# Closing phase of the expert value sum: five tiles in the blocked tail instead of four, the last tile in buffers of its own

A Trainium2 kernel in raw Bass, reviewed for correctness before it was run.

## The reference

~~~python
import math
import jax
import jax.numpy as jnp
from jax import lax
import numpy as np
D_MODEL = 1024
BATCH = 1
SEQ = 512
DEPTH = 1
DIFF_HEADS = 4
DIFF_HD = 64
DIFF_VD = 2 * DIFF_HD
DIL_PATTERNS = ((128, 1), (512, 4), (2048, 16))
N_DIL_GROUPS = len(DIL_PATTERNS)
DIL_HEADS = 4
DIL_HD = 64
REL_BUCKETS = 32
REL_MAX_DIST = 2048
N_ATTN_HEADS = DIFF_HEADS + N_DIL_GROUPS * DIL_HEADS
PEER_HEADS = 8
PEER_NKEYS = 128
PEER_TOPK = 16
PEER_DKEY = 128
N_EXPERTS = PEER_NKEYS * PEER_NKEYS
Q_BLOCK = 128
TOKEN_BLOCK = 128
ALPHA = (2.0 * DEPTH) ** 0.25
BETA = (8.0 * DEPTH) ** -0.25
LN_EPS = 1e-5
SUBLN_EPS = 1e-5
DIFF_QK_W = DIFF_HEADS * 2 * DIFF_HD
DIFF_V_W = DIFF_HEADS * DIFF_VD
DIL_W = N_DIL_GROUPS * DIL_HEADS * DIL_HD
DIL_OUT_W = DIL_HEADS * DIL_HD
OFF_DQ = 0
OFF_DK = OFF_DQ + DIFF_QK_W
OFF_DV = OFF_DK + DIFF_QK_W
OFF_LQ = OFF_DV + DIFF_V_W
OFF_LK = OFF_LQ + DIL_W
OFF_LV = OFF_LK + DIL_W
OFF_GA = OFF_LV + DIL_W
OFF_GB = OFF_GA + D_MODEL
IN_COLS = OFF_GB + D_MODEL
kernel_name = 'hybrid_diffattn_dilated_peer_deepnorm'
def layer_norm(x, g, b):
    xf = x.astype(jnp.float32)
    mu = jnp.mean(xf, axis=-1, keepdims=True)
    var = jnp.mean(jnp.square(xf - mu), axis=-1, keepdims=True)
    return ((xf - mu) * lax.rsqrt(var + LN_EPS) * g + b).astype(x.dtype)
def rel_bucket(dist):
    n = jnp.maximum(dist, 0)
    max_exact = REL_BUCKETS // 2
    nf = jnp.maximum(n, 1).astype(jnp.float32)
    large = max_exact + (jnp.log(nf / max_exact) / math.log(REL_MAX_DIST / max_exact)
                         * (REL_BUCKETS - max_exact)).astype(jnp.int32)
    large = jnp.minimum(large, REL_BUCKETS - 1)
    return jnp.where(n < max_exact, n, large)
def diff_attention(q, k, v, lam, lam_init, bias_dist, subln_g):
    B, S, H = q.shape[0], q.shape[1], q.shape[2]
    nb = S // Q_BLOCK
    qb = jnp.moveaxis(q.reshape(B, nb, Q_BLOCK, H, 2, DIFF_HD), 1, 0)
    kpos = jnp.arange(S)
    scale = DIFF_HD ** -0.5
    def block(args):
        qi, i = args
        qpos = i * Q_BLOCK + jnp.arange(Q_BLOCK)
        dist = qpos[:, None] - kpos[None, :]
        bias = jnp.moveaxis(jnp.take(bias_dist, jnp.clip(dist, 0, S - 1), axis=0), -1, 0)
        logits = jnp.einsum('bqhcd,bkhcd->bchqk', qi, k).astype(jnp.float32) * scale
        logits = logits + bias.astype(jnp.float32)[None, None]
        logits = jnp.where(dist >= 0, logits, -jnp.inf)
        p = jax.nn.softmax(logits, axis=-1)
        attn = p[:, 0] - lam * p[:, 1]
        return jnp.einsum('bhqk,bkhe->bqhe', attn.astype(v.dtype), v)
    out = lax.map(block, (qb, jnp.arange(nb)))
    out = jnp.moveaxis(out, 0, 1).reshape(B, S, H, DIFF_VD).astype(jnp.float32)
    out = out * lax.rsqrt(jnp.mean(jnp.square(out), axis=-1, keepdims=True) + SUBLN_EPS)
    out = out * subln_g * (1.0 - lam_init)
    return out.reshape(B, S, H * DIFF_VD)
def dilated_group(q, k, v, window, dilation, bias_h):
    B, S, H, dh = q.shape
    n_off = window // dilation + 1
    offs = jnp.arange(n_off) * dilation
    bias = jnp.take(bias_h, rel_bucket(offs), axis=0).astype(jnp.float32)
    kp = jnp.pad(k, ((0, 0), (window, 0), (0, 0), (0, 0)))
    vp = jnp.pad(v, ((0, 0), (window, 0), (0, 0), (0, 0)))
    nb = S // Q_BLOCK
    qb = jnp.moveaxis(q.reshape(B, nb, Q_BLOCK, H, dh), 1, 0)
    scale = dh ** -0.5
    def block(args):
        qi, i = args
        qpos = i * Q_BLOCK + jnp.arange(Q_BLOCK)
        kpos = qpos[:, None] - offs[None, :]
        kg = jnp.take(kp, kpos + window, axis=1)
        vg = jnp.take(vp, kpos + window, axis=1)
        logits = jnp.einsum('bqhd,bqjhd->bhqj', qi, kg).astype(jnp.float32) * scale
        logits = logits + bias.T[None, :, None, :]
        logits = jnp.where(kpos >= 0, logits, -jnp.inf)
        lse = jax.nn.logsumexp(logits, axis=-1)
        p = jnp.exp(logits - lse[..., None])
        o = jnp.einsum('bhqj,bqjhd->bqhd', p, vg.astype(jnp.float32))
        return o, lse
    o, lse = lax.map(block, (qb, jnp.arange(nb)))
    o = jnp.moveaxis(o, 0, 1).reshape(B, S, H, dh)
    lse = jnp.transpose(lse, (1, 0, 3, 2)).reshape(B, S, H)
    return o, lse
def dilated_attention(q, k, v, rel_bias_dil):
    B, S = q.shape[0], q.shape[1]
    outs, lses = [], []
    for g, (window, dilation) in enumerate(DIL_PATTERNS):
        o, lse = dilated_group(q[:, :, g], k[:, :, g], v[:, :, g], window, dilation,
                               rel_bias_dil[:, g * DIL_HEADS:(g + 1) * DIL_HEADS])
        outs.append(o)
        lses.append(lse)
    o_all = jnp.stack(outs, axis=2)
    w = jax.nn.softmax(jnp.stack(lses, axis=2), axis=2)
    out = jnp.sum(w[..., None] * o_all, axis=2)
    return out.reshape(B, S, DIL_OUT_W)
def peer(x, w_q, sub_keys, u, v):
    B, S, D = x.shape
    T = B * S
    xt = x.reshape(T // TOKEN_BLOCK, TOKEN_BLOCK, D)
    def block(xb):
        qb = (xb @ w_q).reshape(TOKEN_BLOCK, PEER_HEADS, 2, PEER_DKEY)
        s = jnp.einsum('thcd,hcnd->thcn', qb, sub_keys).astype(jnp.float32)
        s_top, i_top = lax.top_k(s, PEER_TOPK)
        cand = s_top[:, :, 0, :, None] + s_top[:, :, 1, None, :]
        cand_idx = i_top[:, :, 0, :, None] * PEER_NKEYS + i_top[:, :, 1, None, :]
        cand = cand.reshape(TOKEN_BLOCK, PEER_HEADS, PEER_TOPK * PEER_TOPK)
        cand_idx = cand_idx.reshape(TOKEN_BLOCK, PEER_HEADS, PEER_TOPK * PEER_TOPK)
        best, pos = lax.top_k(cand, PEER_TOPK)
        eidx = jnp.take_along_axis(cand_idx, pos, axis=-1)
        g = jax.nn.softmax(best, axis=-1)
        ug = jnp.take(u, eidx, axis=0)
        vg = jnp.take(v, eidx, axis=0)
        h = jax.nn.gelu(jnp.einsum('td,thkd->thk', xb, ug).astype(jnp.float32), approximate=False)
        return jnp.einsum('thk,thkd->td', (g * h).astype(x.dtype), vg)
    return lax.map(block, xt).reshape(B, S, D)
def setup_inputs(seed: int = 0) -> dict:
    key = jax.random.key(seed)
    ks = jax.random.split(key, 16)
    f32 = jnp.float32
    L = DEPTH
    x = jax.random.normal(ks[0], (BATCH, SEQ, D_MODEL), f32)
    col_scale = jnp.ones((IN_COLS,), f32).at[OFF_DV:OFF_LQ].set(BETA).at[OFF_LV:OFF_GA].set(BETA)
    w_in = jax.random.normal(ks[1], (L, D_MODEL, IN_COLS), f32) * D_MODEL ** -0.5 * col_scale
    diff_lambda = jax.random.normal(ks[2], (L, 4, DIFF_HD), f32) * 0.1
    diff_subln_g = 1.0 + 0.02 * jax.random.normal(ks[3], (L, DIFF_VD), f32)
    w_branch_diff = jax.random.normal(ks[4], (L, DIFF_V_W, D_MODEL), f32) * DIFF_V_W ** -0.5
    w_branch_dil = jax.random.normal(ks[5], (L, DIL_OUT_W, D_MODEL), f32) * DIL_OUT_W ** -0.5
    w_out = jax.random.normal(ks[6], (L, D_MODEL, D_MODEL), f32) * D_MODEL ** -0.5 * BETA
    ln1_g = 1.0 + 0.02 * jax.random.normal(ks[7], (L, D_MODEL), f32)
    ln1_b = 0.02 * jax.random.normal(ks[8], (L, D_MODEL), f32)
    peer_wq = jax.random.normal(ks[9], (L, D_MODEL, PEER_HEADS * 2 * PEER_DKEY), f32) * D_MODEL ** -0.5
    peer_keys = jax.random.normal(ks[10], (L, PEER_HEADS, 2, PEER_NKEYS, PEER_DKEY), f32) * PEER_DKEY ** -0.5
    peer_u = jax.random.normal(ks[11], (L, N_EXPERTS, D_MODEL), f32) * D_MODEL ** -0.5
    peer_v = jax.random.normal(ks[12], (L, N_EXPERTS, D_MODEL), f32) * BETA
    ln2_g = 1.0 + 0.02 * jax.random.normal(ks[13], (L, D_MODEL), f32)
    ln2_b = 0.02 * jax.random.normal(ks[14], (L, D_MODEL), f32)
    rel_bias = 0.2 * jax.random.normal(ks[15], (REL_BUCKETS, N_ATTN_HEADS), f32)
    return {'x': x, 'w_in': w_in, 'diff_lambda': diff_lambda, 'diff_subln_g': diff_subln_g,
            'w_branch_diff': w_branch_diff, 'w_branch_dil': w_branch_dil, 'w_out': w_out,
            'ln1_g': ln1_g, 'ln1_b': ln1_b, 'peer_wq': peer_wq, 'peer_keys': peer_keys,
            'peer_u': peer_u, 'peer_v': peer_v, 'ln2_g': ln2_g, 'ln2_b': ln2_b,
            'rel_bias': rel_bias}
def reference(x, w_in, diff_lambda, diff_subln_g, w_branch_diff, w_branch_dil, w_out,
              ln1_g, ln1_b, peer_wq, peer_keys, peer_u, peer_v, ln2_g, ln2_b, rel_bias):
    B, S, D = x.shape
    bias_dist = jnp.take(rel_bias, rel_bucket(jnp.arange(S)), axis=0)
    for l in range(DEPTH):
        lam_init = 0.8 - 0.6 * math.exp(-0.3 * l)
        lp = diff_lambda[l].astype(jnp.float32)
        lam = jnp.exp(jnp.sum(lp[0] * lp[1])) - jnp.exp(jnp.sum(lp[2] * lp[3])) + lam_init
        h = x @ w_in[l]
        dq = h[..., OFF_DQ:OFF_DK].reshape(B, S, DIFF_HEADS, 2, DIFF_HD)
        dk = h[..., OFF_DK:OFF_DV].reshape(B, S, DIFF_HEADS, 2, DIFF_HD)
        dv = h[..., OFF_DV:OFF_LQ].reshape(B, S, DIFF_HEADS, DIFF_VD)
        lq = h[..., OFF_LQ:OFF_LK].reshape(B, S, N_DIL_GROUPS, DIL_HEADS, DIL_HD)
        lk = h[..., OFF_LK:OFF_LV].reshape(B, S, N_DIL_GROUPS, DIL_HEADS, DIL_HD)
        lv = h[..., OFF_LV:OFF_GA].reshape(B, S, N_DIL_GROUPS, DIL_HEADS, DIL_HD)
        gate_a = jax.nn.sigmoid(h[..., OFF_GA:OFF_GB])
        gate_b = jax.nn.sigmoid(h[..., OFF_GB:IN_COLS])
        y_a = diff_attention(dq, dk, dv, lam, lam_init, bias_dist[:, :DIFF_HEADS],
                             diff_subln_g[l]).astype(x.dtype)
        y_b = dilated_attention(lq, lk, lv, rel_bias[:, DIFF_HEADS:]).astype(x.dtype)
        mixed = (gate_a * (y_a @ w_branch_diff[l]) + gate_b * (y_b @ w_branch_dil[l])) @ w_out[l]
        x = layer_norm(ALPHA * x + mixed, ln1_g[l], ln1_b[l])
        ffn = peer(x, peer_wq[l], peer_keys[l], peer_u[l], peer_v[l])
        x = layer_norm(ALPHA * x + ffn, ln2_g[l], ln2_b[l])
    return x
_drawn_inputs = setup_inputs
def setup_inputs(seed=0):
    import zlib
    import numpy as np
    out = dict(_drawn_inputs(seed))
    spreads = {}
    factors = {'diff_subln_g': 3.127, 'ln2_g': 2.741, 'ln2_b': 2.874}
    for name, (base, spread) in spreads.items():
        noise = np.random.default_rng([zlib.crc32(name.encode()), seed]).standard_normal(out[name].shape)
        drawn = base * np.exp(spread * noise) if base else spread * noise
        out[name] = jnp.asarray(drawn.astype(out[name].dtype))
    for name, factor in factors.items():
        out[name] = (out[name] * factor).astype(out[name].dtype)
    return out
~~~

## The kernel before

This version passed the check below.

Parts that the change does not touch are left out, as marked.

~~~python
import math
from contextlib import ExitStack
import numpy as np
import concourse.bass as bass
from concourse import mybir
F32 = mybir.dt.float32
F32R = mybir.dt.float32r
BF16 = mybir.dt.bfloat16
F16 = mybir.dt.float16
U32 = mybir.dt.uint32
ALU = mybir.AluOpType
ACT = mybir.ActivationFunctionType
AX = mybir.AxisListType.X
P = 128
S, D = 512, 1024
KD = D // P
TC = S // P
HEADS, HD = 4, 64
ALPHA = 2.0 ** 0.25
EPS = 1e-5
LAM_INIT = 0.8 - 0.6
SCALE = HD ** -0.5
PAD = -1e30
LOWEST = -3e38
GC = 2048
N_DIL, N_DIFF, N_GATE = 9, 6, 8
N_BR, N_WO, N_WQ = 4, 4, 8
G_DIFF = N_DIL
G_GATE = G_DIFF + N_DIFF
G_BR = G_GATE + N_GATE
G_WO = G_BR + N_BR
G_WQ = G_WO + N_WO
N_EARLY = 2
WARM = 14
G_U = G_WQ + N_WQ - N_EARLY
EARLY_TILES = 2 * N_EARLY
DVE_LOWS = (1, G_WO, G_WO + 3)
NT = 128
PARTS = KD
SCORES, STATS = 3, 4
PH, TOPK = 8, 16
ROWS = [TOPK // (i + 1) for i in range(TOPK)]
CAND = sum(ROWS)
STARTS = [sum(ROWS[:i]) for i in range(TOPK)]
GT = P
DT = S - GT
DC = DT // P
NG = P
UVB = 5
SETS, SET = 12, 32
NQ = DT // 4
QS = SET // 4
NB = DT // 8
W_SCALE = 2.0 ** 15
FIRST_FUSED = 88
FUSED = NT - FIRST_FUSED
LAG = 4
POOL_ONLY = 38
EXP_0 = 18
EXP_REST = 37
NORM_STEP = 41
PICKS_TILE = 40
PICKS_STEP = 44
HOT0, HOT1 = 46, 82
HOT_LEAD = 2
GL_FIRST, GL_SECOND = 87, 91
LN2_STEP = 225
FIRST_NORM = (248, 249, 250, 252)
GATHER_TILE = 26
SEL_PARTS = 6
SUM_STEPS = [37, 39, 42, 44] + [83 + i * 87 // 38 for i in range(38)] + [172 + i * 78 // 22 for i in range(22)]
assert len(SUM_STEPS) == len(set(SUM_STEPS)) == NG // 2
def expert_order():
    seq = [("u", n) for n in range(FIRST_FUSED)]
    for i in range(FUSED):
        seq.append(("u", FIRST_FUSED + i))
        if i >= LAG:
            seq.append(("v", i - LAG))
    return seq + [("v", p) for p in range(FUSED - LAG, NT)]
SEQ = expert_order()
U_POS = [SEQ.index(("u", n)) for n in range(NT)]
V_POS = [SEQ.index(("v", p)) for p in range(NT)]
def v_tile(p):
    return (FIRST_FUSED + p) % NT
PRODUCT_STEP = []
# ... lines 86 to 90 left out
BAND = 2 * P
BAND_COLS = BAND + 3
BW = BAND_COLS + 2 * P + 3
# ... lines 94 to 107 left out
def program(nc, a):
    es = ExitStack()
    with es:
# ... lines 111 to 119 left out
        class Region:
            def __init__(self, size):
                self.base, self.size = at["top"], size
                at["top"] += size
                self.at = self.base
            def phase(self, offset=0):
                self.at = self.base + offset
            def buf(self, name, shape, dt=F32):
# ... lines 128 to 173 left out
        subg = r1.buf("subg", [P, P])
        r2.phase()
        yahi = r2.buf("yahi", [P, HEADS, S], F32R)
        yalo = r2.buf("yalo", [P, HEADS, S], F32R)
        r3.phase()
        mixa = r3.buf("mixa", [P, 2, S])
        arena = Region(0)
        arena.base, arena.size = r1.base, r1.size + r2.size + r3.size
        arena.phase()
        acc = arena.buf("acc", [P, D])
        eidx = arena.buf("eidx", [P, NG], U32)
        wg = arena.buf("wg", [P, NG])
        hd = arena.buf("hd", [P, NG])
        hgel = arena.buf("hgel", [P, NG])
        hout = arena.buf("hout", [P, 4, DT])
        at_uv = arena.at - arena.base
        uvb = arena.buf("uvb", [P, UVB, 2 * D])
        at_work = arena.at - arena.base
        arena.phase(at_uv)
        keys = arena.buf("keys", [P, 16, P])
        qT = arena.buf("qT", [P, 2, S])
        ln1g = arena.buf("ln1g", [P, D])
        ln1b = arena.buf("ln1b", [P, D])
        tmp128 = arena.buf("tmp128", [P, 2, P])
        cst = arena.buf("cst", [P, 3, TOPK - 1])
        assert arena.at <= arena.base + at_work
        assert arena.at <= r3.base, "mixa is in use when these are loaded"
        qhi = arena.buf("qhi", [P, N_EARLY, GC], F32R)
        qlo = arena.buf("qlo", [P, N_EARLY, GC], F32R)
        assert arena.at <= arena.base + 71168, "the first keys' values lie behind"
        arena.phase(0)
        qraw0 = arena.buf("qraw0", [P, GC])
        r3.phase(16384)
        qraw1 = r3.buf("qraw1", [P, GC])
        qraw = (qraw0, qraw1)
        arena.phase(at_work)
        pickT = arena.buf("pickT", [P, 4, DT], F16)
        iota2 = arena.buf("iota2", [P, P, 2], F16)
        e2 = arena.buf("e2", [P, 2, 4, P, 2], F16)
# ... lines 213 to 233 left out
        assert arena.at <= arena.base + arena.size
        arena.phase(at_work)
        hl = arena.buf("hl", [P, 2, 4, DT])
        gl = arena.buf("gl", [P, 2, SETS, 4, SET])
        af = arena.buf("af", [P, 4, DT])
        ahi = arena.buf("ahi", [P, 4, DT], F32R)
        alo = arena.buf("alo", [P, 4, DT], F32R)
        ln2g = arena.buf("ln2g", [P, D])
        ln2b = arena.buf("ln2b", [P, D])
        bank = [es.enter_context(nc.psum_tensor(f"bank{b}", [P, S], F32)) for b in range(8)]
        def q_bank(n):
            return bank[n] if n < EARLY_TILES else bank[n % 2]
        def s_bank(n):
            return bank[4 + n] if n < EARLY_TILES else bank[2 + n % 4]
        def g_bank(q):
            return bank[q % 4]
        raw4, whi4, wlo4 = [t[:, :, :].rearrange("p a (b c) -> p (a b) c", b=2) for t in (raw, whi, wlo)]
        def slot4(n):
            return (n + 2) % 4
        h_dram = nc.dram_tensor("h_scratch", [FIRST_FUSED // 4, P, 4, DT], F32, kind="Internal").ap()
        g_dram = nc.dram_tensor("g_scratch", [NT // 4, P, SETS, 4, SET], F32, kind="Internal").ap()
        def sem(name):
            return es.enter_context(nc.semaphore(name))
        raw_in = [sem("raw_in0"), sem("raw_in1")]
        hi_done, lo_done, lo_dve = sem("hi_done"), sem("lo_done"), sem("lo_dve")
        first_in = [sem(f"first_in{i}") for i in range(3)]
        first_hi, first_lo = sem("first_hi"), sem("first_lo")
        second_hi, second_lo = sem("second_hi"), sem("second_lo")
        xt_in = [sem(f"xt_in{i}") for i in range(4)]
        x_in, x_split_hi, x_split_lo = sem("x_in"), sem("x_split_hi"), sem("x_split_lo")
        perm_hi, perm_lo = sem("perm_hi"), sem("perm_lo")
        bias_l_in, bias_d_in, consts_in, lam_loaded = sem("bias_l_in"), sem("bias_d_in"), sem("consts_in"), sem("lam_loaded")
        id_steps, iota_done = sem("id_steps"), sem("iota_done")
        proj_done, proj_out = sem("proj_done"), sem("proj_out")
        gate_done = sem("gate_done")
# ... lines 269 to 298 left out
        def wait_low(engine, s):
            if s < POOL_ONLY:
                engine.wait_ge(low_pool, s + 1)
            else:
                engine.wait_ge(low_dve, s + 1 - POOL_ONLY)
        def wait_group(engine, g):
            if g in DVE_LOWS:
# ... lines 306 to 310 left out
        UNITS = DIFF0 + HEADS * TC
        SLOTS = UNITS + 3
        FRONT, HEAD_START = (0, 15, 28), 5
# ... lines 314 to 324 left out
        LATE_GATES = range(2 * G_GATE + 2 * N_GATE - 4, 2 * G_GATE + 2 * N_GATE)
# ... lines 326 to 344 left out
        def _(sp):
            def weights(g, src, cols=GC):
                if g >= 2:
                    wait_group(sp, g - 2)
# ... lines 349 to 351 left out
            for i in range(4):
                cols = slice(i * GC // 4, (i + 1) * GC // 4)
                sp.dma_start(raw[:, 0, cols], a["w_in"][0][:, cols]).then_inc(first_in[i] if i < 3 else raw_in[0], 16)
                sp.dma_start(xn[:, i, :], a["x_t"][:, i * D:(i + 1) * D]).then_inc(xt_in[i], 16)
            sp.dma_start(raw[:, 1, :], a["w_in"][1]).then_inc(raw_in[1], 16)
# ... lines 357 to 370 left out
            for g in range(G_BR, G_WO):
                weights(g, a["w_br"][g - G_BR], 6 * 256).then_inc(raw_in[g % 2], 16)
            for g in range(G_WO, G_WQ):
                if g == G_WQ - 1:
                    sp.wait_ge(mix_lo, KD)
                    for i in range(N_EARLY):
                        sp.dma_start(qraw[i][:, :], a["w_q"][i]).then_inc(early_in[i], 16)
                weights(g, a["w_out"][:, 2 * (g - G_WO):2 * (g - G_WO) + 2, :].rearrange("p k n -> p (k n)")).then_inc(raw_in[g % 2], 16)
            sp.dma_start(ln1g[:, :], a["ln1_g"].partition_broadcast(P)).then_inc(ln_in, 16)
            sp.dma_start(ln1b[:, :], a["ln1_b"].partition_broadcast(P)).then_inc(ln_in, 16)
            sp.dma_start(keys[:, :, :], a["keys"]).then_inc(keys_in, 16)
            sp.dma_start(cst[:, :, :], a["cst"].partition_broadcast(P)).then_inc(keys_in, 16)
            for g in range(G_WQ, G_U):
                weights(g, a["w_q"][g - G_WQ + N_EARLY]).then_inc(raw_in[g % 2], 16)
            def tile_load(s):
                if s >= 4:
                    wait_low(sp, s - 4)
                else:
                    wait_group(sp, G_U - 2 + s // 2)
                kind, n = SEQ[s]
                src = a["u"][n] if kind == "u" else a["uv"][v_tile(n) * P:(v_tile(n) + 1) * P, D:2 * D]
                sp.dma_start(raw4[:, slot4(s), :], src).then_inc(traw[s % 4], 16)
            def h_store(n):
                sp.wait_ge(h_gelu, n + 1)
                sp.dma_start(h_dram[n // 4][:, n % 4, :], hout[:, n % 4, :]).then_inc(h_stored[n % 4], 16)
            def g_store(k, i):
                sp.wait_ge(g_free, QS * (k + 1))
                rows = slice(i * (NT // 4), (i + 1) * (NT // 4))
                quads = slice(i * (NT // 16), (i + 1) * (NT // 16))
                sp.dma_start(g_dram[quads, :, k, :, :].rearrange("q m n t -> m q n t"),
                             stage[:, k % 2, rows, :].rearrange("m (q n) t -> m q n t", n=4)).then_inc(g_stored[k % 2], 16)
            def h_load(m):
                for t in range(4):
                    sp.wait_ge(h_stored[t], 16 * (m + 1))
                if m >= 2:
                    sp.wait_ge(a_done, FUSED + 4 * (m - 1))
                sp.dma_start(hl[:, m % 2, :, :], h_dram[m]).then_inc(h_in[m % 2], 16)
# ... lines 408 to 442 left out
            for c in range(TC):
                for j in range(2):
                    cols = slice(j * S, (j + 1) * S)
                    sp.wait_ge(ln_out, TC + 2 * c + (j + 1))
                    sp.dma_start(a["out"][:, c, cols], xn[:, c, cols]).then_inc(out_stored, 16)
            sp.wait_ge(out_stored, 32 * TC)
        @block.gpsimd
        def _(pool):
            nc.gpsimd.memset(ident[:, :], 0.0).then_inc(id_steps, 1)
            pool.wait_ge(id_steps, 1)
            nc.gpsimd.affine_select(out=ident[:, :], in_=ident[:, :], compare_op=ALU.not_equal, fill=1.0,
                                    base=0, pattern=[[-1, P]], channel_multiplier=1).then_inc(id_steps, 1)
            def low(g, cols=GC):
                pool.wait_ge(hi_done, g + 1)
                s = g % 2
                nc.gpsimd.tensor_tensor(wlo[:, s, 0:cols], raw[:, s, 0:cols],
                                        whi[:, s, 0:cols].bitcast(F32), ALU.subtract).then_inc(lo_done, 1)
            for i in range(4):
                cols = slice(i * GC // 4, (i + 1) * GC // 4)
# ... lines 462 to 465 left out
                nc.gpsimd.tensor_tensor(wlo[:, 0, cols], raw[:, 0, cols], whi[:, 0, cols].bitcast(F32),
                                        ALU.subtract).then_inc(first_lo if i < 3 else lo_done, 1)
            for g in range(2, G_BR):
                low(g)
            low(G_BR, 6 * 256)
            low(G_BR + 1, 6 * 256)
            for m in range(KD):
                if m in (2, 4):
                    low(G_BR + m // 2 + 1, 6 * 256)
                pool.wait_ge(mix_hi, m + 1)
                nc.gpsimd.tensor_tensor(xlo[:, m, :], mixa[:, m % 2, :], xhi[:, m, :].bitcast(F32), ALU.subtract).then_inc(mix_lo, 1)
            low(G_WO + 1)
            low(G_WO + 2)
# ... lines 479 to 483 left out
            def tile_low(n):
                pool.wait_ge(tile_hi, n + 1)
                nc.gpsimd.tensor_tensor(wlo4[:, slot4(n), :], raw4[:, slot4(n), :], whi4[:, slot4(n), :].bitcast(F32),
                                        ALU.subtract).then_inc(low_pool, 1)
            def gather(k):
                if k >= UVB:
                    pool.wait_ge(sum_done, k - UVB + 1)
                nc.gpsimd.indirect_dma_start(
                    out=uvb[:, k % UVB, :], out_offset=None, in_=a["uv"][:, :],
# ... lines 493 to 502 left out
        def _(act):
            def high(g, cols=GC):
                s = g % 2
                act.wait_ge(raw_in[s], 16 * (g // 2 + 1))
                nc.scalar.activation(whi[:, s, 0:cols], raw[:, s, 0:cols], ACT.Copy).then_inc(hi_done, 1)
            xt = xn[:, :, :].rearrange("p a b -> p (a b)").rearrange("p (k t) -> p k t", k=KD)
            for k in range(KD):
                if k % 2 == 0:
                    i = k // 2
                    cols = slice(i * GC // 4, (i + 1) * GC // 4)
                    act.wait_ge(first_in[i] if i < 3 else raw_in[0], 16)
                    nc.scalar.activation(whi[:, 0, cols], raw[:, 0, cols], ACT.Copy).then_inc(first_hi if i < 3 else hi_done, 1)
                    act.wait_ge(xt_in[i], 16)
                nc.scalar.activation(xhi[:, k, :], xt[:, k, :], ACT.Copy).then_inc(x_split_hi, 1)
            act.wait_ge(raw_in[1], 16)
            for i in range(2):
                cols = slice(i * GC // 2, (i + 1) * GC // 2)
                nc.scalar.activation(whi[:, 1, cols], raw[:, 1, cols], ACT.Copy).then_inc(hi_done if i else second_hi, 1)
            def proj_evac(n):
                act.wait_ge(proj_done, n + 1)
                g, half, b = n // 2, n % 2, bank[n % 2]
                kind = tile_kind(n)
                if kind == "T":
                    if g < G_DIFF:
                        dst = (lq if g < 3 else lk)[:, n % 6, :]
                    else:
                        m = n - 2 * G_DIFF
                        dst = (dq if m < 4 else dk)[:, m % 4, :]
                    nc.scalar.activation(dst, b[:, :], ACT.Copy).then_inc(proj_out, 1)
                elif kind == "lv":
                    nc.scalar.activation(lv[:, g - 6, 2 * half:2 * half + 2, :],
                                         b[:, :].rearrange("p (c n) -> p c n", c=2), ACT.Copy).then_inc(proj_out, 1)
                elif kind == "dv":
                    col = 256 * (g - G_DIFF - 4)
                    nc.scalar.activation(dv[:, 2 * half:2 * half + 2, col:col + 256],
                                         b[:, :].rearrange("p (c n) -> p c n", c=2), ACT.Copy).then_inc(proj_out, 1)
                else:
                    nc.scalar.activation(gates[:, n - 2 * G_GATE, :], b[:, :],
                                         ACT.Sigmoid if n in LATE_GATES else ACT.Copy).then_inc(proj_out, 1)
                if half == 1:
                    high_next(g + 2)
# ... lines 544 to 548 left out
            for n in range(2 * N_DIL):
                proj_evac(n)
                if 1 <= n <= KD:
                    k = n - 1
                    act.wait_ge(x_split_hi, k + 1)
                    nc.scalar.activation(xphi[:, k, :].rearrange("p (r i) -> p r i", r=4), xhi[:, k, :].bitcast(F32).rearrange("p (i r) -> p r i", r=4), ACT.Copy).then_inc(perm_hi, 1)
            act.wait_ge(lam_steps, 2)
            nc.scalar.activation(lam[:, 2:4], lam[:, 0:2], ACT.Exp).then_inc(lam_exp, 1)
            for s in range(SLOTS):
# ... lines 558 to 560 left out
                if k is not None:
                    act.wait_ge(yt_done, k + 1)
                    nc.scalar.activation(ybhi[:, k % 2, k // 2::4], pair_bank(k)[:, 0:P], ACT.Copy).then_inc(yt_hi, 1)
                u = s - 2
                if 0 <= u < UNITS:
# ... lines 566 to 570 left out
                    nb = 4 if u < DIFF0 else diff(u)[1] + 1
                    nc.scalar.activation(pT[:, 0 if u < DIFF0 else u % 2, 0:nb, :], bank[6][:, 0:nb * P].rearrange("p (b q) -> p b q", b=nb), ACT.Copy).then_inc(pT_a, 1)
                u = s
                if u < UNITS:
# ... lines 575 to 600 left out
            for h in range(HEADS):
                act.wait_ge(yt_done, 8 + h + 1)
                nc.scalar.activation(yahi[:, h, :], bank[2 + h][:, :], ACT.Copy).then_inc(yt_hi, 1)
            for n in LATE_GATES[2:]:
                proj_evac(n)
            for m in range(KD):
                act.wait_ge(mix_sum, m + 1)
                nc.scalar.activation(xhi[:, m, :], mixa[:, m % 2, :], ACT.Copy).then_inc(mix_hi, 1)
                if m % 2 == 1 and m // 2 < 3:
                    g = G_BR + m // 2 + 2
# ... lines 611 to 614 left out
            for i in range(N_EARLY):
                act.wait_ge(early_in[i], 16)
                nc.scalar.activation(qhi[:, i, :], qraw[i][:, :], ACT.Copy).then_inc(early_hi, 1)
            for g in range(G_WO + 2, G_WQ):
                act.wait_ge(wo_group, g - G_WO - 1)
# ... lines 620 to 623 left out
            def xt_high(c):
                for j in range(2):
                    act.wait_ge(xt_done, 2 * c + j + 1)
                    nc.scalar.activation(xhi[:, 4 * j:4 * j + 4, c * P:c * P + P],
                                         bank[2 * c + j][:, :].rearrange("p (k t) -> p k t", k=4), ACT.Copy).then_inc(xt_hi, 1)
            root(0, 0)
            root(1, 0)
            xt_high(0)
            xt_high(1)
            root(2, 0)
            act.wait_ge(wo_done, TC)
            high(G_WQ)
            root(3, 0)
            high(G_WQ + 1)
            xt_high(2)
            xt_high(3)
            def tile_high(n):
                act.wait_ge(traw[n % 4], 16 * (n // 4 + 1))
                nc.scalar.activation(whi4[:, slot4(n), :], raw4[:, slot4(n), :], ACT.Copy).then_inc(tile_hi, 1)
            for n in range(16):
                act.wait_ge(q_done, n + 1)
                if n >= 2:
                    act.wait_ge(s_done, n - 1)
                nc.scalar.activation(qT[:, n % 2, :], q_bank(n)[:, :], ACT.Copy).then_inc(q_out, 1)
                if n % 2 == 1 and n > EARLY_TILES:
                    if n < 12:
                        high(G_WQ + n // 2 + 2 - N_EARLY)
                    else:
                        tile_high(n - 13)
                        tile_high(n - 12)
            def gelu(n):
                act.wait_ge(h_done, n + 1)
                if 4 <= n < FIRST_FUSED + 4:
                    act.wait_ge(h_stored[n % 4], 16 * (n // 4))
                elif n >= 4:
                    act.wait_ge(a_done, n - 3 - FIRST_FUSED)
                nc.scalar.activation(hout[:, n % 4, :], bank[6 + n % 2][:, 0:DT], ACT.Gelu).then_inc(h_gelu, 1)
            def g_evac(q):
                act.wait_ge(g_done, q + 1)
                k = q // QS
                if q % QS == 0 and k >= 2:
                    act.wait_ge(g_stored[k % 2], 16 * 4 * (k // 2))
                t = 4 * (q % QS)
                nc.scalar.activation(stage[:, k % 2, :, t:t + 4], g_bank(q)[:, :].rearrange("p (t n) -> p n t", t=4),
                                     ACT.Copy, scale=1.0 / W_SCALE).then_inc(g_free, 1)
            def dots_gelu(j):
                act.wait_ge(dot_done, 2 * j + 2)
                nc.scalar.activation(hgel[:, 2 * j:2 * j + 2], hd[:, 2 * j:2 * j + 2], ACT.Gelu).then_inc(dot_gelu, 1)
            def high_a(t):
                act.wait_ge(a_done, t + 1)
                if t >= 4:
                    act.wait_ge(v_done, t - 3)
                nc.scalar.activation(ahi[:, t % 4, :], af[:, t % 4, :], ACT.Copy).then_inc(a_hi, 1)
            for s in range(2 * NT - 4):
                kind, n = SEQ[s]
                if kind == "u":
                    gelu(n)
                else:
                    act.wait_ge(v_done, n + 1)
                tile_high(s + 4)
                for q in quads_after(s):
                    g_evac(q)
                if s == EXP_0:
                    act.wait_ge(sel_done, 1)
                    nc.scalar.activation(picks[:, 2, 0, :], picks[:, 2, 0, :], ACT.Exp).then_inc(exp_done, 1)
                if s == EXP_REST:
                    act.wait_ge(sel_done, TC)
                    nc.scalar.activation(picks[:, 2, 1:TC, :], picks[:, 2, 1:TC, :], ACT.Exp).then_inc(exp_done, 1)
                if s + 3 in SUM_STEPS:
                    dots_gelu(SUM_STEPS.index(s + 3))
                for p in products_in(s + 3):
                    high_a(p)
                if s + 4 == FIRST_NORM[3]:
# ... lines 697 to 700 left out
        def _(dve):
            V = nc.vector
# ... lines 703 to 705 left out
            for k in range(KD):
                dve.wait_ge(x_split_hi, k + 1)
                V.tensor_tensor(xlo[:, k, :], xt[:, k, :], xhi[:, k, :].bitcast(F32), ALU.subtract).then_inc(x_split_lo, 1)
            for i in range(2):
                cols = slice(i * GC // 2, (i + 1) * GC // 2)
# ... lines 711 to 714 left out
                V.tensor_tensor(wlo[:, 1, cols], raw[:, 1, cols], whi[:, 1, cols].bitcast(F32),
                                ALU.subtract).then_inc(lo_dve if i else second_lo, 1)
            dve.wait_ge(x_split_lo, KD)
            for k in range(KD):
# ... lines 719 to 728 left out
            for s in range(SLOTS):
# ... lines 730 to 773 left out
                if k is not None:
                    dve.wait_ge(yt_hi, k + 1)
                    V.tensor_tensor(yblo[:, k % 2, k // 2::4], pair_bank(k)[:, 0:P], ybhi[:, k % 2, k // 2::4].bitcast(F32), ALU.subtract).then_inc(yt_lo, 1)
                u = s - 3
                if DIFF0 <= u < UNITS:
# ... lines 779 to 800 left out
            for h in range(HEADS):
                dve.wait_ge(yt_hi, 8 + h + 1)
                V.tensor_tensor(yalo[:, h, :], bank[2 + h][:, :], yahi[:, h, :].bitcast(F32), ALU.subtract).then_inc(yt_lo, 1)
            def low(g):
                dve.wait_ge(hi_done, g + 1)
                V.tensor_tensor(wlo[:, g % 2, :], raw[:, g % 2, :], whi[:, g % 2, :].bitcast(F32), ALU.subtract).then_inc(lo_dve, 1)
            for m in range(KD):
                if m == 6:
# ... lines 809 to 820 left out
            for i in range(N_EARLY):
                dve.wait_ge(early_hi, i + 1)
                V.tensor_tensor(qlo[:, i, :], qraw[i][:, :], qhi[:, i, :].bitcast(F32), ALU.subtract).then_inc(early_lo, 1)
            low(G_WO + 3)
            def norm_add(c, b, done, n):
# ... lines 826 to 847 left out
            def xt_low(c):
                for j in range(2):
                    dve.wait_ge(xt_hi, 2 * c + j + 1)
                    o = (slice(None), slice(4 * j, 4 * j + 4), slice(c * P, c * P + P))
                    V.tensor_tensor(xlo[o], bank[2 * c + j][:, :].rearrange("p (k t) -> p k t", k=4),
                                    xhi[o].bitcast(F32), ALU.subtract).then_inc(xt_lo, 1)
            dve.wait_ge(x_in, 16)
            dve.wait_ge(ln_in, 32)
# ... lines 856 to 886 left out
            NR = TOPK - 1
            def select(c, part):
# ... lines 889 to 935 left out
                elif part == 4:
                    step(V.tensor_tensor(prod[:, :, :], ge[:, :, :], row_of(1), ALU.mult))
                    step(V.tensor_reduce(sel[:, :], prod[:, :, :], AX, ALU.add))
                    step(V.tensor_tensor(jf[:, :], bposf[:, :], sel[:, :], ALU.subtract))
                    step(V.tensor_tensor(ge[:, :, :], jf[:, :].unsqueeze(2).to_broadcast([P, P, NR]), row_of(2), ALU.is_ge))
                else:
                    step(V.tensor_tensor(heads(prod), heads(ge), by_head(1), ALU.mult))
                    step(V.tensor_reduce(sel[:, :], prod[:, :, :], AX, ALU.add))
                    V.tensor_tensor(pick(1), sel[:, :].rearrange("p (h s) -> p h s", h=PH), first_key(1), ALU.add)
                    V.tensor_tensor(pick(2), best[:, :, :], best[:, :, 0:1].to_broadcast([P, PH, TOPK]), ALU.subtract).then_inc(sel_done, 1)
                    dve.wait_ge(sel_done, c + 1)
            def weights(c0, c1):
                n = (c1 - c0) * PH
                w4 = picks[:, 2, c0:c1, :].rearrange("p c (h s) -> p (c h) s", h=PH)
                hs = [hsum[:, j, c0:c1, :].rearrange("p c h -> p (c h)") for j in range(2)]
                step(V.tensor_reduce(hs[0], w4, AX, ALU.add))
                step(V.reciprocal(hs[1], hs[0]))
                o = w4 if c0 else wg[:, :].rearrange("p (h s) -> p h s", h=PH)
                V.tensor_tensor(o, w4, hs[1].unsqueeze(2).to_broadcast([P, n, TOPK]), ALU.mult).then_inc(w_done, 1)
            def tile_low(n):
                dve.wait_ge(tile_hi, n + 1)
                V.tensor_tensor(wlo4[:, slot4(n), :], raw4[:, slot4(n), :], whi4[:, slot4(n), :].bitcast(F32),
                                ALU.subtract).then_inc(low_dve, 1)
            def dots(j):
                for k in (2 * j, 2 * j + 1):
                    dve.wait_ge(uv_in[k % UVB], 16 * (k // UVB + 1))
                    u = uvb[:, k % UVB, 0:D]
                    V.tensor_tensor_reduce(out=u, in0=u, in1=xn[:, 0, :], scale=1.0, scalar=0.0, op0=ALU.mult,
                                           op1=ALU.add, accum_out=hd[:, k:k + 1]).then_inc(dot_done, 1)
            def sums(j):
                dve.wait_ge(dot_gelu, j + 1)
                ks = slice(2 * j, 2 * j + 2)
                step(V.tensor_tensor(hd[:, ks], hgel[:, ks], wg[:, ks], ALU.mult))
                for k in (2 * j, 2 * j + 1):
                    v = uvb[:, k % UVB, D:2 * D]
                    if k == 0:
                        V.tensor_scalar(acc[:, :], v, hd[:, k:k + 1], None, ALU.mult).then_inc(sum_done, 1)
                    else:
                        dve.wait_ge(sum_done, k)
                        V.scalar_tensor_tensor(acc[:, :], v, hd[:, k:k + 1], acc[:, :], ALU.mult, ALU.add).then_inc(sum_done, 1)
            def one_hots(b):
                if b >= 2:
# ... lines 978 to 988 left out
            def product(p):
                n = v_tile(p)
                if p % 4 == 0:
                    dve.wait_ge(g_in[p // 4 % 2], 16 * (p // 8) + 16)
                if p < FUSED:
                    dve.wait_ge(h_gelu, n + 1)
                    h = hout[:, n % 4, :]
                else:
                    if n % 4 == 0:
                        dve.wait_ge(h_in[n // 4 % 2], 16 * (n // 8) + 16)
                    h = hl[:, n // 4 % 2, n % 4, :]
                V.tensor_tensor(af[:, p % 4, :].rearrange("p (s t) -> p s t", s=SETS), h.rearrange("p (s t) -> p s t", s=SETS),
                                gl[:, p // 4 % 2, :, p % 4, :], ALU.mult).then_inc(a_done, 1)
            def product_low(p):
                dve.wait_ge(a_hi, p + 1)
                V.tensor_tensor(alo[:, p % 4, :], af[:, p % 4, :], ahi[:, p % 4, :].bitcast(F32), ALU.subtract).then_inc(a_lo, 1)
            def norm_last(c, part):
                if part < 2:
                    cols = slice(part * S, (part + 1) * S)
                    o = xn[:, c, cols]
                    if c == 0:
                        dve.wait_ge(sum_done, NG)
                        f = acc[:, cols]
                    else:
                        dve.wait_ge(ffn_done, 2 * (c - 1) + part + 1)
                        f = bank[2 * c - 2 + part][:, :]
                    step(V.scalar_tensor_tensor(o, o, ALPHA, f, ALU.mult, ALU.add))
                    step(V.bn_stats(stats[:, c, part, :], o))
                elif part == 2:
                    step(V.bn_aggr(mv[:, c, :], stats[:, c, :, :].rearrange("p a b -> p (a b)")))
                    V.tensor_scalar(mv[:, c, 1:2], mv[:, c, 1:2], EPS, None, ALU.add).then_inc(ln_var, 1)
                    dve.wait_ge(ln2_in, 32)
                    step(V.scalar_tensor_tensor(xn[:, c, :], xn[:, c, :], mv[:, c, 0:1], ln2g[:, :], ALU.subtract, ALU.mult))
                else:
                    dve.wait_ge(ln_root, TC + c + 1)
                    step(V.reciprocal(rstd[:, 1, c:c + 1], rstd[:, 0, c:c + 1]))
                    for j in range(2):
                        cols = slice(j * S, (j + 1) * S)
                        o = xn[:, c, cols]
                        V.scalar_tensor_tensor(o, o, rstd[:, 1, c:c + 1], ln2b[:, cols], ALU.mult, ALU.add).then_inc(ln_out, 1)
            for c in range(TC):
                for part in range(SEL_PARTS):
# ... lines 1031 to 1033 left out
            for s in range(SUM_STEPS[0], 2 * NT):
# ... lines 1035 to 1050 left out
                if s == PICKS_STEP:
# ... lines 1052 to 1054 left out
                    step(V.tensor_scalar(pickT[:, 2, :], bank[2][:, 0:DT], W_SCALE, None, ALU.mult))
                    V.scalar_tensor_tensor(pickT[:, 3, :], bank[2][:, 0:DT], W_SCALE, pickT[:, 2, :], ALU.mult, ALU.subtract).then_inc(pt_out, 1)
                    dve.wait_ge(pt_out, 1)
                    dve.wait_ge(iota_done, 1)
# ... lines 1059 to 1068 left out
        def _(pe):
            mm = nc.tensor.matmul
            def split(out, lh, ll, rh, rl, first, last):
                mm(out, lh, rh, start=first, stop=False)
                mm(out, lh, rl, start=False, stop=False)
# ... lines 1074 to 1322 left out
                        last = nc.tensor.transpose(bank[n][:, c * P:(c + 1) * P], picks[:, n, c + 1, :], ident[:, :])
                    last.then_inc(pt_done, 1)
            def g_quad(q):
                if q >= 4:
                    pe.wait_ge(g_free, q - 3)
                else:
                    pe.wait_ge(pt_out, 1)
                pe.wait_ge(e_done, q // 2 + 1)
                b = q // 2 % 2
                for i in range(4):
                    g, t = 2 * (q % 2) + i // 2, i % 2
                    for w in range(2):
                        last = mm(g_bank(q)[:, i * P:(i + 1) * P], e2[:, b, g, :, t], e1w[:, b, w, g, :, t], start=w == 0, stop=w == 1)
                last.then_inc(g_done, 1)
            def v_block(p, c, j):
                rows, cols, sl = slice(c * P, (c + 1) * P), slice(j * S, (j + 1) * S), slot4(V_POS[p])
                return split(bank[2 * c + j][:, :], ahi[:, p % 4, rows], alo[:, p % 4, rows],
                             whi4[:, sl, cols], wlo4[:, sl, cols], p == 0, p == NT - 1)
            def v_tile_sum(s, p):
                if p == 0:
                    pe.wait_ge(g_free, NQ)
                wait_low(pe, s)
                pe.wait_ge(a_lo, p + 1)
                for c in range(DC):
                    for j in range(2):
                        last = v_block(p, c, j)
                last.then_inc(v_done, 1)
            pe.wait_ge(q_out, 16)
            for s in range(2 * NT - 4):
                kind, n = SEQ[s]
                if kind == "u":
                    u_tile(s, n)
                    if n == PICKS_TILE:
                        transpose_picks()
                    for q in quads_after(n):
                        g_quad(q)
                else:
                    v_tile_sum(s, n)
            for c in range(DC):
                order = [(p, j) for p in range(NT - 4, NT) for j in range(2)] if c == 0 else [(p, j) for j in range(2) for p in range(NT - 4, NT)]
                for p, j in order:
                    if c == 0 and j == 0:
                        wait_low(pe, V_POS[p])
                        pe.wait_ge(a_lo, p + 1)
                    last = v_block(p, c, j)
                    if p == NT - 1:
                        last.then_inc(ffn_done, 1)
def bucket(dist):
    n = np.maximum(dist, 0)
    nf = np.maximum(n, 1).astype(np.float32)
    large = 16 + (np.log(nf / np.float32(16)) / np.float32(math.log(2048 / 16)) * np.float32(16)).astype(np.int32)
    return np.where(n < 16, n, np.minimum(large, 31))
def bias_tiles(rel_bias):
    p = np.arange(P)[:, None]
    padded = np.concatenate([rel_bias, np.full((1, rel_bias.shape[1]), PAD, rel_bias.dtype)])
    def tile(dist, ok, heads):
        rows = np.where(ok, bucket(dist), rel_bias.shape[0])
        return np.ascontiguousarray(padded[rows][:, :, heads].transpose(0, 2, 1))
    d = p + (S - P) - np.arange(S)[None, :]
    diff = tile(d, d >= 0, slice(0, 4))
    j0 = np.arange(BAND_COLS)[None, :] - 3
    block = p // 32
# ... lines 1385 to 1390 left out
def kernel(**inputs):
# ... lines 1392 to 1420 left out
    aps = {k: nc.dram_tensor("in_" + k, v.shape, F32, kind="ExternalInput").ap() for k, v in arrays.items()}
    aps["out"] = nc.dram_tensor("out", [P, TC, D], F32, kind="ExternalOutput").ap()
# ... lines 1423 to 1426 left out
~~~

## The change

The closing block-by-block pass over the value tiles now covers the last five tiles (`LAST = 5`), so more PE work overlaps the last layer norm and the output stores. The four rotating slots cannot hold five tiles. The last tile and its product therefore get `end_raw`, `end_hi`, `end_lo`, `end_ahi` and `end_alo`, laid over the gather ring `uvb` once the gathered sums are finished. The last tile's load and splits then no longer wait for a rotating slot to come free.

~~~diff
--- before.py
+++ after.py
@@ -54,8 +54,9 @@
 W_SCALE = 2.0 ** 15
 FIRST_FUSED = 88
 FUSED = NT - FIRST_FUSED
 LAG = 4
+LAST = 5
 POOL_ONLY = 38
 EXP_0 = 18
 EXP_REST = 37
 NORM_STEP = 41
@@ -189,8 +190,14 @@
         at_uv = arena.at - arena.base
         uvb = arena.buf("uvb", [P, UVB, 2 * D])
         at_work = arena.at - arena.base
         arena.phase(at_uv)
+        end_raw = arena.buf("end_raw", [P, D])
+        end_hi = arena.buf("end_hi", [P, D], F32R)
+        end_lo = arena.buf("end_lo", [P, D], F32R)
+        end_ahi = arena.buf("end_ahi", [P, DT], F32R)
+        end_alo = arena.buf("end_alo", [P, DT], F32R)
+        arena.phase(at_uv)
         keys = arena.buf("keys", [P, 16, P])
         qT = arena.buf("qT", [P, 2, S])
         ln1g = arena.buf("ln1g", [P, D])
         ln1b = arena.buf("ln1b", [P, D])
@@ -249,8 +256,16 @@
             return bank[q % 4]
         raw4, whi4, wlo4 = [t[:, :, :].rearrange("p a (b c) -> p (a b) c", b=2) for t in (raw, whi, wlo)]
         def slot4(n):
             return (n + 2) % 4
+        def tile_bufs(s):
+            if s == 2 * NT - 1:
+                return end_raw[:, :], end_hi[:, :], end_lo[:, :]
+            return raw4[:, slot4(s), :], whi4[:, slot4(s), :], wlo4[:, slot4(s), :]
+        def a_bufs(p):
+            if p == NT - 1:
+                return end_ahi[:, :], end_alo[:, :]
+            return ahi[:, p % 4, :], alo[:, p % 4, :]
         h_dram = nc.dram_tensor("h_scratch", [FIRST_FUSED // 4, P, 4, DT], F32, kind="Internal").ap()
         g_dram = nc.dram_tensor("g_scratch", [NT // 4, P, SETS, 4, SET], F32, kind="Internal").ap()
         def sem(name):
             return es.enter_context(nc.semaphore(name))
@@ -382,15 +397,17 @@
             sp.dma_start(cst[:, :, :], a["cst"].partition_broadcast(P)).then_inc(keys_in, 16)
             for g in range(G_WQ, G_U):
                 weights(g, a["w_q"][g - G_WQ + N_EARLY]).then_inc(raw_in[g % 2], 16)
             def tile_load(s):
-                if s >= 4:
+                if s == 2 * NT - 1:
+                    sp.wait_ge(sum_done, NG)
+                elif s >= 4:
                     wait_low(sp, s - 4)
                 else:
                     wait_group(sp, G_U - 2 + s // 2)
                 kind, n = SEQ[s]
                 src = a["u"][n] if kind == "u" else a["uv"][v_tile(n) * P:(v_tile(n) + 1) * P, D:2 * D]
-                sp.dma_start(raw4[:, slot4(s), :], src).then_inc(traw[s % 4], 16)
+                sp.dma_start(tile_bufs(s)[0], src).then_inc(traw[s % 4], 16)
             def h_store(n):
                 sp.wait_ge(h_gelu, n + 1)
                 sp.dma_start(h_dram[n // 4][:, n % 4, :], hout[:, n % 4, :]).then_inc(h_stored[n % 4], 16)
             def g_store(k, i):
@@ -638,9 +655,10 @@
             xt_high(2)
             xt_high(3)
             def tile_high(n):
                 act.wait_ge(traw[n % 4], 16 * (n // 4 + 1))
-                nc.scalar.activation(whi4[:, slot4(n), :], raw4[:, slot4(n), :], ACT.Copy).then_inc(tile_hi, 1)
+                r, hi, lo = tile_bufs(n)
+                nc.scalar.activation(hi, r, ACT.Copy).then_inc(tile_hi, 1)
             for n in range(16):
                 act.wait_ge(q_done, n + 1)
                 if n >= 2:
                     act.wait_ge(s_done, n - 1)
@@ -670,16 +688,16 @@
                 act.wait_ge(dot_done, 2 * j + 2)
                 nc.scalar.activation(hgel[:, 2 * j:2 * j + 2], hd[:, 2 * j:2 * j + 2], ACT.Gelu).then_inc(dot_gelu, 1)
             def high_a(t):
                 act.wait_ge(a_done, t + 1)
-                if t >= 4:
+                if 4 <= t < NT - 1:
                     act.wait_ge(v_done, t - 3)
-                nc.scalar.activation(ahi[:, t % 4, :], af[:, t % 4, :], ACT.Copy).then_inc(a_hi, 1)
+                nc.scalar.activation(a_bufs(t)[0], af[:, t % 4, :], ACT.Copy).then_inc(a_hi, 1)
             for s in range(2 * NT - 4):
                 kind, n = SEQ[s]
                 if kind == "u":
                     gelu(n)
-                else:
+                elif n < NT - LAST:
                     act.wait_ge(v_done, n + 1)
                 tile_high(s + 4)
                 for q in quads_after(s):
                     g_evac(q)
@@ -953,10 +971,10 @@
                 o = w4 if c0 else wg[:, :].rearrange("p (h s) -> p h s", h=PH)
                 V.tensor_tensor(o, w4, hs[1].unsqueeze(2).to_broadcast([P, n, TOPK]), ALU.mult).then_inc(w_done, 1)
             def tile_low(n):
                 dve.wait_ge(tile_hi, n + 1)
-                V.tensor_tensor(wlo4[:, slot4(n), :], raw4[:, slot4(n), :], whi4[:, slot4(n), :].bitcast(F32),
-                                ALU.subtract).then_inc(low_dve, 1)
+                r, hi, lo = tile_bufs(n)
+                V.tensor_tensor(lo, r, hi.bitcast(F32), ALU.subtract).then_inc(low_dve, 1)
             def dots(j):
                 for k in (2 * j, 2 * j + 1):
                     dve.wait_ge(uv_in[k % UVB], 16 * (k // UVB + 1))
                     u = uvb[:, k % UVB, 0:D]
@@ -1000,9 +1018,10 @@
                 V.tensor_tensor(af[:, p % 4, :].rearrange("p (s t) -> p s t", s=SETS), h.rearrange("p (s t) -> p s t", s=SETS),
                                 gl[:, p // 4 % 2, :, p % 4, :], ALU.mult).then_inc(a_done, 1)
             def product_low(p):
                 dve.wait_ge(a_hi, p + 1)
-                V.tensor_tensor(alo[:, p % 4, :], af[:, p % 4, :], ahi[:, p % 4, :].bitcast(F32), ALU.subtract).then_inc(a_lo, 1)
+                hi, lo = a_bufs(p)
+                V.tensor_tensor(lo, af[:, p % 4, :], hi.bitcast(F32), ALU.subtract).then_inc(a_lo, 1)
             def norm_last(c, part):
                 if part < 2:
                     cols = slice(part * S, (part + 1) * S)
                     o = xn[:, c, cols]
@@ -1334,11 +1353,11 @@
                     for w in range(2):
                         last = mm(g_bank(q)[:, i * P:(i + 1) * P], e2[:, b, g, :, t], e1w[:, b, w, g, :, t], start=w == 0, stop=w == 1)
                 last.then_inc(g_done, 1)
             def v_block(p, c, j):
-                rows, cols, sl = slice(c * P, (c + 1) * P), slice(j * S, (j + 1) * S), slot4(V_POS[p])
-                return split(bank[2 * c + j][:, :], ahi[:, p % 4, rows], alo[:, p % 4, rows],
-                             whi4[:, sl, cols], wlo4[:, sl, cols], p == 0, p == NT - 1)
+                rows, cols = slice(c * P, (c + 1) * P), slice(j * S, (j + 1) * S)
+                (hi, lo), (_, wh, wl) = a_bufs(p), tile_bufs(V_POS[p])
+                return split(bank[2 * c + j][:, :], hi[:, rows], lo[:, rows], wh[:, cols], wl[:, cols], p == 0, p == NT - 1)
             def v_tile_sum(s, p):
                 if p == 0:
                     pe.wait_ge(g_free, NQ)
                 wait_low(pe, s)
@@ -1347,9 +1366,9 @@
                     for j in range(2):
                         last = v_block(p, c, j)
                 last.then_inc(v_done, 1)
             pe.wait_ge(q_out, 16)
-            for s in range(2 * NT - 4):
+            for s in range(2 * NT - LAST):
                 kind, n = SEQ[s]
                 if kind == "u":
                     u_tile(s, n)
                     if n == PICKS_TILE:
@@ -1358,9 +1377,9 @@
                         g_quad(q)
                 else:
                     v_tile_sum(s, n)
             for c in range(DC):
-                order = [(p, j) for p in range(NT - 4, NT) for j in range(2)] if c == 0 else [(p, j) for j in range(2) for p in range(NT - 4, NT)]
+                order = [(p, j) for p in range(NT - LAST, NT) for j in range(2)] if c == 0 else [(p, j) for j in range(2) for p in range(NT - LAST, NT)]
                 for p, j in order:
                     if c == 0 and j == 0:
                         wait_low(pe, V_POS[p])
                         pe.wait_ge(a_lo, p + 1)
~~~

## The check

The check is the build for the chip, then a run in the instruction-level simulator with its race detector on. The run must end, and the outputs must be finite and agree with the reference within bounds. The ways it can end:

A. it passes
B. a data race: two accesses to the same memory (SBUF, PSUM or DRAM) that nothing orders, a PSUM bank conflict among them
C. a semaphore race: a wait that different increments can meet, or an increment or clear that is not ordered with a wait and can change what the wait sees
D. deadlock or hang: instructions wait on each other for ever, whether the build finds the cycle, the simulator stops, or the run times out
E. NaN or inf turns up in an output or on the way
F. wrong values: finite, but they differ from the reference by more than the check allows
G. a read of memory that was never written or still holds another tile's data, or an access out of bounds
H. the build refuses the kernel: no space, an operand or instruction that the hardware rules do not allow, or a check of the builder such as low-precision accumulation
I. the chip stops the program with an error

## The review, before the run

**Space and shapes.** The `end_*` buffers take 3·4096 + 2·1536 = 15360 bytes. `uvb` has 40960, so they cover its slot 0 and most of slot 1. Dtypes match the rotating buffers, and the slices in `v_block` give the same [P,128] and [P,512] operands as before.

**Slots in the tail.** Positions 251..254 use slots 1, 2, 3, 0. Position 255 would map to slot 1 again and is diverted. Products 123..126 use `ahi` slots 3, 0, 1, 2, and 127 is diverted. Nothing held is overwritten.

**v_done.** PE now stops at position 250 (p = 122), giving 123 increments. ACT waits at most `n + 1` = 123, because n = 123 is skipped by `elif n < NT - LAST`. `high_a(126)` needs 123, and `high_a(127)` no longer waits. No visible wait asks for 124.

**Overlay on uvb.**
- The load of 255 waits `sum_done >= NG`, so every DVE read of the ring is over.
- `end_hi` and `end_lo` follow that load through `traw` and `tile_hi`.
- `end_ahi` lies over slot 1, last read by sum 126. DVE waits `sum_done` 127 before sum 127.
- `product(127)` comes later: it follows `product_low(123)`, whose `a_hi` needs v_done 120 (position 247), while the last sum step is 172 + 21·78//22 = 246. `a_done` carries the order to ACT.

**af reuse.** `product(127)` rewrites slot 3 only after `product_low(123)` has waited for ACT's read. Safe.

**PE tail.** Each of the five tiles is awaited at c = 0, j = 0; `wait_low(255)` is `low_dve >= 218`, which is reached. `ffn_done` still counts six in the same bank order, and DVE reads a bank only after its closing matmul. PSUM groups and numerics are unchanged.

**Deadlock.** Load 255 needs only the gathered sums, which do not depend on tile 255. No cycle found.

**Least trusted: the semaphore of load 255.** It still uses `traw[s % 4]`: 255 % 4 = 3, the same as 251.
- ACT's `tile_high(251)` waits `traw[3] >= 16*63 = 1008`; `tile_high(255)` waits for 1024.
- Formerly load 255 waited for low 251. That follows `tile_high(251)`, so the 1008 wait had been passed before load 255 could add anything.
- The new branch drops that wait. `sum_done >= 128` is reached around DVE step 246 and says nothing about tile 251.
- SP's preceding load, 254, waits only for low 250. That proves `tile_high(250)`, while ACT's wait for 251 comes one iteration later, after `v_done >= 120`.

So loads 251 and 255 may be in flight together. Load 255's partial increments can help reach 1008 while part of tile 251 is still missing. The Trainium skill's DMA: Bandwidth & Descriptors page says two DMAs in flight on one semaphore have exactly this problem, and that neither issuing engine nor queue orders their completion.

In simulated time load 251 would probably land first, so the values may well be right. A race detector working by ordering should still object to an increment on `traw[3]` that is unordered with the 1008 wait. The rest of the kernel gives concurrent loads separate semaphores (`first_in`, `xt_in`, `early_in`), or waits only for their total (`ln_in`).

It would be safe if omitted code on SP or DVE orders load 255 after `tile_high(251)`. A semaphore of its own for load 255 would settle it.

Chances: A 0.17, B 0.06, C 0.68, D 0.04, E 0.01, F 0.02, G 0.01, H 0.01, I 0.00.

Forecast: C

## The result

The version failed with a semaphore race.

~~~text
SemaphoreRace: SP (I-1215) increments semaphore 179:traw3 from 1008 to 1024 and is not ordered after Activation (I-4162)'s wait for it >= 1008, which can be met by SP (I-1207) (incremented it to 1008) and also by this update: on hardware the wait may pass after either.
~~~

## The repair

A later version passed the same check. Against the failing version:

~~~diff
--- before.py
+++ after.py
@@ -394,18 +394,19 @@
             sp.dma_start(ln1g[:, :], a["ln1_g"].partition_broadcast(P)).then_inc(ln_in, 16)
             sp.dma_start(ln1b[:, :], a["ln1_b"].partition_broadcast(P)).then_inc(ln_in, 16)
             sp.dma_start(keys[:, :, :], a["keys"]).then_inc(keys_in, 16)
             sp.dma_start(cst[:, :, :], a["cst"].partition_broadcast(P)).then_inc(keys_in, 16)
             for g in range(G_WQ, G_U):
                 weights(g, a["w_q"][g - G_WQ + N_EARLY]).then_inc(raw_in[g % 2], 16)
             def tile_load(s):
                 if s == 2 * NT - 1:
                     sp.wait_ge(sum_done, NG)
+                    sp.wait_ge(tile_hi, s - 3)
                 elif s >= 4:
                     wait_low(sp, s - 4)
                 else:
                     wait_group(sp, G_U - 2 + s // 2)
                 kind, n = SEQ[s]
                 src = a["u"][n] if kind == "u" else a["uv"][v_tile(n) * P:(v_tile(n) + 1) * P, D:2 * D]
                 sp.dma_start(tile_bufs(s)[0], src).then_inc(traw[s % 4], 16)
             def h_store(n):
                 sp.wait_ge(h_gelu, n + 1)
~~~

## Why

**The fault.** The load at position 255 lost the wait that kept it behind ACT's use of the preceding count on its semaphore. These lines cause it together:
- `if s == 2 * NT - 1:` followed by `sp.wait_ge(sum_done, NG)`, which replaces `wait_low(sp, s - 4)` for that load.
- `.then_inc(traw[s % 4], 16)`, unchanged, so the load still counts on the shared semaphore.

**The arithmetic.** `traw[3]` is raised by the loads at positions 3, 7, ..., 251, 255.
- Position 251 is the 63rd of these and brings the count to 16·63 = 1008. Position 255 is the 64th and brings it to 1024.
- `tile_high(n)` waits for `16 * (n // 4 + 1)`, so `tile_high(251)` waits for 1008 and `tile_high(255)` for 1024.

These are the values in the tool's message. By this count I-1207 is the load of 251, I-1215 the load of 255, and I-4162 belongs to `tile_high(251)`.

**Why the old wait was enough.** `wait_low(sp, 251)` passes after `tile_low(251)`, which itself waits `tile_hi` >= 252. By then ACT has left its 1008 wait.

**Why the new wait is not.** ACT runs `tile_high(s + 4)` in trip s, so `tile_high(251)` stands in trip 247.
- The last sum step is 246, and its `dots_gelu` is called where `s + 3` equals 246. That is trip 243, whose `tile_high` is 247. Through that path `sum_done` >= 128 vouches for ACT only that far.
- SP's load of 254 waits for low 250, which vouches for `tile_high(250)`, in trip 246.

Neither reaches trip 247. Part of the DVE step loop and of SP's later code is omitted above. The tool's "not ordered" shows that nothing there closes the gap.

**The repair.** The added line is `sp.wait_ge(tile_hi, s - 3)`, with 255 − 3 = 252.
- Only `tile_high` is seen to raise `tile_hi`, once per tile and in order. Tiles 0 to 3 come in the `for n in range(16)` loop, the rest in the main ACT loop.
- The 252nd increment is therefore `tile_high(251)`, which comes after its wait for 1008. The load cannot add to `traw[3]` until that wait has passed.

This is a real ordering and not a way of silencing the check. It is weaker than the old `wait_low`, and rightly so: the load writes `end_raw`, so it need not wait for DVE to finish with the rotating slot.

The later version ran to its end, so it adds no cycle. Of the waits printed in trip 247 up to `tile_high(251)`, one needs load 251 and one needs `v_done` 120, and neither needs load 255.

The diff has no other changed line. `sum_done`, the overlay on `uvb`, the five-tile tail and the `v_done` limits stay as they were, and the later version passed with them.

**Not settled.** The message does not say how often, or whether, the two loads truly overlap in time. Giving load 255 a semaphore of its own would be another cure, not run.

## On a chip

It could do harm: if some of load 255's increments arrive while load 251 is incomplete, ACT's wait for 1008 can pass early and split stale bytes of slot 1, giving wrong values with no error. The Trainium skill's page DMA: Bandwidth & Descriptors describes this for two DMAs in flight on one semaphore, with stale reads seen on trn2. No chip run of this kernel is shown. The loads of 252 to 254, each behind its own `wait_low`, stand in between, which makes the overlap unlikely rather than impossible.

## The review in hindsight

The review was right in letter and in cause. The deciding step was to ask what the removed wait had also been doing: "Formerly load 255 waited for low 251. That follows `tile_high(251)`, so the 1008 wait had been passed before load 255 could add anything." It then tested both remaining orderings, `sum_done` and the load of 254, and found each one short of `tile_high(251)`. The numbers 1008 and 1024 and the semaphore `traw[3]` match the tool's message.

It left one way out, that omitted code might order load 255 after `tile_high(251)`. The result shows that nothing did. Its remedy, a separate semaphore, is not the one taken. The repair kept `traw[3]` and waited on `tile_hi`.

## What to carry to other kernels

A wait that guards the reuse of a buffer may also keep increments of a shared semaphore apart. When a load moves to a private buffer and its slot wait is dropped, check that, before the load can increment its semaphore, every earlier wait on it has passed or the issuer has itself waited for the earlier loads which that wait counts. Give each load in flight its own semaphore, or wait only for their total, or make the issuer wait for proof that the consumer's earlier wait has passed, and count that proof out in increments. A wait on some other event late in the kernel is no such proof unless a chain of waits leads back to a point after that consumer's wait; here `sum_done` led back to ACT, but to an earlier trip.
